# A change to a kernel

A Trainium2 kernel in raw Bass. Each change is traced through the code before it is run; then its result is given, and at the end why.

## The inputs

From the reference program:

~~~python
D_MODEL = 1024
BATCH = 1
SEQ = 1024
DEPTH = 1
DEC_BATCH = 8
DEC_SEQ = 4
PAST_LEN = 8192
PAGE_SIZE = 128
D_CONV = D_MODEL // 2
CONV_WIDTH = 31
GLA_HEADS = 4
GLA_DK = D_MODEL // 8
GLA_DV = D_MODEL // 4
GLA_RANK = 16
GLA_GATE_NORM = 16.0
GLA_CHUNK = 16
QK_W = GLA_HEADS * GLA_DK
V_W = GLA_HEADS * GLA_DV
N_GROUPS = 4
EXPERTS_PER_GROUP = 8
N_EXPERTS = N_GROUPS * EXPERTS_PER_GROUP
TOP_K = 2
D_EXPERT = D_MODEL // 2
ROUTE_BLOCK = 128
EPS = 1e-6
IN_SPLITS = (2 * D_CONV, QK_W, QK_W, V_W, V_W, GLA_RANK, D_MODEL, D_MODEL)
IN_WIDTH = sum(IN_SPLITS)
kernel_name = "hybrid_conv_gla_hiermoe_step"
_drawn_inputs = setup_inputs
def setup_inputs(seed: int = 0) -> dict:
    key = jax.random.key(seed)
    ks = jax.random.split(key, 32)
    f32 = jnp.float32
    nrm = lambda k, shape, s: jax.random.normal(k, shape, f32) * s
    L_ = DEPTH
    return {
        "x_prompt": nrm(ks[0], (BATCH, SEQ, D_MODEL), 1.0),
        "x_sample": nrm(ks[1], (DEC_BATCH, DEC_SEQ, D_MODEL), 1.0),
        "state_conv": nrm(ks[2], (L_, DEC_BATCH, CONV_WIDTH - 1, D_CONV), 0.5),
        "state_gla": nrm(ks[3], (L_, DEC_BATCH, GLA_HEADS, GLA_DK, GLA_DV), 0.3),
        "norm_mix": 1.0 + nrm(ks[4], (L_, D_MODEL), 0.02),
        "w_in": nrm(ks[5], (L_, D_MODEL, IN_WIDTH), D_MODEL ** -0.5),
        "b_gates": nrm(ks[6], (L_, 2 * D_MODEL), 0.02),
        "w_gla_gate_up": nrm(ks[7], (L_, GLA_RANK, QK_W), GLA_RANK ** -0.5),
        "b_gla_gate_up": nrm(ks[8], (L_, QK_W), 0.1),
        "conv_dw": nrm(ks[9], (L_, CONV_WIDTH, D_CONV), CONV_WIDTH ** -0.5),
        "conv_db": nrm(ks[10], (L_, D_CONV), 0.02),
        "conv_ln_g": 1.0 + nrm(ks[11], (L_, D_CONV), 0.02),
        "conv_ln_b": nrm(ks[12], (L_, D_CONV), 0.02),
        "w_conv_out": nrm(ks[13], (L_, D_CONV, D_MODEL), D_CONV ** -0.5),
        "gla_norm_g": 1.0 + nrm(ks[14], (L_, V_W), 0.02),
        "w_gla_out": nrm(ks[15], (L_, V_W, D_MODEL), V_W ** -0.5),
        "w_out": nrm(ks[16], (L_, D_MODEL, D_MODEL), D_MODEL ** -0.5),
        "norm_ffn": 1.0 + nrm(ks[17], (L_, D_MODEL), 0.02),
        "w_router_group": nrm(ks[18], (L_, D_MODEL, N_GROUPS), D_MODEL ** -0.5),
        "b_router_group": nrm(ks[19], (L_, N_GROUPS), 0.01),
        "w_router_expert": nrm(ks[20], (L_, D_MODEL, N_EXPERTS), D_MODEL ** -0.5),
        "b_router_expert": nrm(ks[21], (L_, N_EXPERTS), 0.01),
        "w_expert_gate": nrm(ks[22], (L_, N_EXPERTS, D_MODEL, D_EXPERT), D_MODEL ** -0.5),
        "w_expert_up": nrm(ks[23], (L_, N_EXPERTS, D_MODEL, D_EXPERT), D_MODEL ** -0.5),
        "w_expert_down": nrm(ks[24], (L_, N_EXPERTS, D_EXPERT, D_MODEL), D_EXPERT ** -0.5),
        "norm_final": 1.0 + nrm(ks[25], (D_MODEL,), 0.02),
    }
def setup_inputs(seed=0):
    import zlib
    import numpy as np
    out = dict(_drawn_inputs(seed))
    spreads = {}
    factors = {'b_gates': 4.414,
     'conv_ln_b': 12.061,
     'gla_norm_g': 14.589,
     'b_router_group': 13.693,
     'b_router_expert': 15.347,
     'norm_final': 22.025,
     'conv_db': 3.282,
     'conv_ln_g': 12.45,
     'norm_ffn': 4.253}
    for name, (base, spread) in spreads.items():
        noise = np.random.default_rng([zlib.crc32(name.encode()), seed]).standard_normal(out[name].shape)
        drawn = base * np.exp(spread * noise) if base else spread * noise
        out[name] = __import__('jax').numpy.asarray(drawn.astype(out[name].dtype))
    for name, factor in factors.items():
        out[name] = (out[name] * factor).astype(out[name].dtype)
    return out
~~~

## The kernel

This version passes the check below. Parts that the changes do not touch are left out, as marked.

~~~python
from contextlib import ExitStack
import concourse.bass as bass
from concourse import mybir
F32 = mybir.dt.float32
FR = mybir.dt.float32r
I32 = mybir.dt.int32
U32 = mybir.dt.uint32
I8 = mybir.dt.int8
ALU = mybir.AluOpType
ACT = mybir.ActivationFunctionType
AX_X = mybir.AxisListType.X
P = 128
# ... lines 13 to 16 left out
def hybrid_layer(nc, a, o):
    SEQ, D = a["x_prompt"].shape[1:]
    NB, NS = a["x_sample"].shape[:2]
    CW = a["conv_dw"].shape[1]
    DC = a["conv_dw"].shape[2]
    _, _, H, DK, DV = a["state_gla"].shape
# ... lines 23 to 27 left out
    S_T = NB * NS
    T = SEQ + S_T
    KC = D // P
    CC = DC // P
    FC = DE // P
    NCH = SEQ // P
    NT = NCH + 1
    BLK = T // 3
    LV = 7
# ... lines 37 to 39 left out
    PAD = CW - 1
    UP = PAD + SEQ
    US = PAD + NS
    UW = UP + NB * US
    assert D == 1024 and T % 3 == 0 and BLK <= 512 and DK == P and DV == 256 and DE == 512
# ... lines 45 to 60 left out
    with ctx:
# ... lines 62 to 82 left out
        O_Y = O_C + 4 * KC * T
        O_G = O_Y + 4 * CC * T
# ... lines 85 to 93 left out
        n_samples = at("n_samples", O_M + 8 * KB2, [P, KC, 2 * S_T], FR)
        mixT = at("mixT", O_A, [P, KC, T])
        uo = at("uo", O_C, [P, KC, T])
        ybuf = at("ybuf", O_Y, [P, CC, T])
        gwork = at("gwork", O_G, [P, LV * H * P])
# ... lines 99 to 148 left out
        wraw = [[at(f"wraw{s}_{KINDS[k]}", W_AT[s][k], [P, SLOT]) for k in range(3)] for s in range(2)]
        wL = [[at(f"wL{s}_{KINDS[k]}", W_AT[s][k], [P, SLOT], FR) for k in range(3)] for s in range(2)]
        wH = [at("wH_gate", O_A, [P, SLOT], FR), at("wH_up", O_A + R16, [P, SLOT], FR),
              at("wH_down", O_B, [P, SLOT], FR)]
        xeH = at("xeH", O_G, [P, 2, KC, P], FR)
        xeL = at("xeL", O_M + 4 * KB2, [P, 2, KC, P], FR)
        mtab = at("mtab", O_G + 2 * 4 * KC * P, [P, 4 * 256])
        hidTH = at("hidTH", O_Y + R16 // 2, [P, FC, P], FR)
        hidTL = at("hidTL", O_Y + R16 // 2 + KB2, [P, FC, P], FR)
        fbuf = at("fbuf", O_A, [P, 2, NT, D])
        def flat(t):
            n = len(t.shape)
            if n == 2:
                return t[:, :]
            if n == 3:
                return t[:, :, :].rearrange("p a b -> p (a b)")
            return t[:, :, :, :].rearrange("p a b c -> p (a b c)")
        qkb = [qkbuf[:, b] for b in range(2)]
        ggate = [flat(gwork)[:, T * b:T * (b + 1)] for b in range(2)]
        xt = [flat(uo)[:, D * t:D * (t + 1)] for t in range(NCH)] + [flat(ybuf)[:, 0:D]]
        xn = [vrbuf[:, b, :] for b in range(2)]
        xjunk = flat(ybuf)[:, 3 * D:4 * D]
        u = flat(uo)[:, 0:CC * UW].rearrange("p (c w) -> p c w", w=UW)
        oT = uo
# ... lines 173 to 178 stand in the diff
        newc = flat(gwork)[:, T:T + CC * NB * PAD].rearrange("p (c n) -> p c n", c=CC)
        sq = [flat(uo)[:, CC * UW + CC * BLK * b:CC * UW + CC * BLK * (b + 1)].rearrange("p (c t) -> p c t", c=CC)
              for b in range(2)]
        st = [stage[:, b, :] for b in range(2)]
        st3 = [flat(stage)[:, 512 * b:512 * (b + 1)] for b in range(4)]
        alow = alow_t[0:RANK, :]
        wup = flat(ybuf)[0:RANK, D:D + QK]
        nmix = onorm[:, :]
        prow = flat(kdn)[0:P, 0:P]
        dwrow = flat(kdn)[0:P, P:2 * P]
        scrow = [flat(ybuf)[:, 2 * D:2 * D + 512], flat(ybuf)[:, 2 * D + 512:3 * D]]
        vch = [vrbuf[:, b, :] for b in range(2)]
        rch = vrbuf[:, 2, :]
        s0buf = [s0_t[:, b, :] for b in range(4)]
        rp = flat(state)
        wr = rp[:, 0:KC * (NG + NE)].rearrange("p (k n) -> p k n", k=KC)
        br = rp[:, 288:324]
        iota_e, iota_g, upper = rp[:, 332:364], rp[:, 364:396], rp[:, 428:556]
        eps_t = small[:, 0:1]
        ss = [small[:, 1:2], small[:, 2:3]]
        rstd = [small[:, 3:4], small[:, 4:5]]
        ss4 = small[:, 5:9]
        rstd4 = small[:, 9:13]
        jidx = small[:, 13:14]
# ... lines 203 to 205 left out
        bk = [t[:, :] for t in banks]
# ... lines 207 to 233 left out
        vr_ready = sem("vr_ready")
        staged = sem("staged")
        spilled = [sem(f"spilled{b}") for b in range(3)]
# ... lines 237 to 243 left out
        conv_made = sem("conv_made")
        mean_var_ready = sem("mean_var_ready")
        centred_normed = sem("centred_normed")
        squared_std = sem("squared_std")
# ... lines 248 to 322 left out
        def rows(t):
            return P if t < NCH else S_T
# ... lines 325 to 330 left out
        NU = 3 * CC
# ... lines 332 to 334 left out
        VRJ = 4 * NT
        xg = [flat(stage)[:, D * b:D * (b + 1)] for b in range(2)]
        yo = [flat(ybuf)[:, D * b:D * (b + 1)] for b in range(2)]
        sgate = flat(ybuf)[:, 3 * D:3 * D + DE]
        hid = flat(ybuf)[:, 3 * D + DE:4 * D]
# ... lines 340 to 397 left out
        def load_w(sp, kind, e, s):
            w = a[("w_expert_gate", "w_expert_up", "w_expert_down")[kind]]
            if isinstance(e, int):
                src = w[0, e].rearrange("(p k) n -> p (k n)", p=P)
            else:
                src = w[0, bass.ds(e, 1)].rearrange("e (p k) n -> p (e k n)", p=P)
            sp.dma_start(wraw[s][kind][:, :], src).then_inc(mw_loaded[s][kind], 16)
        def lev_qem():
            return flat(gwork)[:, 0:NB * H * S_T].rearrange("p (b h t) -> p b h t", b=NB, h=H)
        def lev_kdm():
            return [flat(gwork)[:, 1024 + 512 * b:1536 + 512 * b] for b in range(2)]
        def new_state(dve, b):
# ... lines 410 to 412 left out
            for h in range(H):
                last = dve.scalar_tensor_tensor(
                    st[b % 2][:, h * DV:(h + 1) * DV], s0buf[b % 4][:, h * DV:(h + 1) * DV],
                    ebuf[:, h, b * NS + NS - 1:b * NS + NS], bk[h // 2][:, DV * (h % 2):DV * (h % 2 + 1)],
                    ALU.mult, ALU.add)
            last.then_inc(snew_made, 1)
        def pick(dve, t, r, mp):
            lg = bk[6]
            dve.tensor_tensor(gl[0:r, 0:NG], lg[0:r, 0:NG], br[0:r, 0:NG], ALU.add)
            dve.tensor_tensor(el[0:r, :], lg[0:r, NG:NG + NE], br[0:r, NG:NG + NE], ALU.add)
# ... lines 423 to 432 left out
            dve.tensor_tensor(el[0:r, :], el[0:r, :], off[0:r, :], ALU.add)
# ... lines 434 to 444 left out
            dve.tensor_tensor(mp[0:r, 2, :], mp[0:r, 0, :], mp[0:r, 1, :], ALU.add).then_inc(group_expert_pick, 1)
        def pair_weights(dve, t, r):
            dve.wait_ge(gsum_etop_made, 2 * t + 2)
            dve.reciprocal(psel[0:r, :], gsum[0:r, :])
            dve.tensor_scalar(sume[0:r, :], etop[0:r, :], 1.0, None, ALU.add)
# ... lines 450 to 476 left out
        def third(j):
            return slice(j * BLK, (j + 1) * BLK)
# ... lines 479 to 482 left out
        def vr_spilled(m):
            return 16 * ((2 * NU + m) // 3 + 1)
        def u_parts(c, n):
            b0 = 3 * (n % 2)
            t2 = SEQ - 2 * BLK
            return [(u[:, c, PAD:PAD + BLK], bk[b0][:, 0:BLK]),
                    (u[:, c, PAD + BLK:PAD + 2 * BLK], bk[b0 + 1][:, 0:BLK]),
                    (u[:, c, PAD + 2 * BLK:UP], bk[b0 + 2][:, 0:t2]),
                    (u[:, c, UP:UW].rearrange("p (b w) -> p b w", w=US)[:, :, PAD:US],
                     bk[b0 + 2][:, t2:BLK].rearrange("p (b s) -> p b s", s=NS))]
        block = ctx.enter_context(nc.Block())
        @block.sync
        def _(sp):
# ... lines 496 to 528 left out
            for b in range(3):
                sp.wait_ge(spilled[b], 16 * (2 * NU // 3))
# ... lines 531 to 534 left out
            for b in range(3):
                sp.wait_ge(spilled[b], 16 * ((2 * NU + VRJ) // 3))
# ... lines 537 to 551 left out
            load_qkb(0, slice(SEQ, T), S_T)
            load_v(0, slice(SEQ, T), S_T)
# ... lines 554 to 560 left out
            def load_wo(k):
                dst = wo_raw[k % 4][:, :] if k >= CC else wo_in[:, k, 0:D]
                sp.dma_start(dst, a["w_out"][0][k * P:(k + 1) * P, :]).then_inc(wo_loaded[k % 4], 16)
# ... lines 564 to 571 left out
            load_r(slice(SEQ, T), S_T)
# ... lines 573 to 658 left out
            for t in range(NT):
                sp.wait_ge(f_made, t + 1)
                dst = o["y_prompt"][0, t * P:t * P + P, :] if t < NCH else o["y_sample"].rearrange("b s d -> (b s) d")
                sp.dma_start(dst, fo[t][0:rows(t), :]).then_inc(f_out, 16)
# ... lines 663 to 665 left out
        def _(pool):
            pool.memset(ident[:, :], 0.0).then_inc(const_step, 1)
            pool.memset(mean_w[:, :], 1.0 / DC).then_inc(const_step, 1)
# ... lines 669 to 708 left out
            def spill_unit(w, x, h, j):
                pool.wait_ge(staged, NU * w + x + 1)
                pool.dma_start(qkb_scr[w, h, :, j * BLK:(j + 1) * BLK], st3[x % 3][:, 0:BLK]) \
                    .then_inc(spilled[x % 3], 16)
            for x in range(NU):
                spill_unit(0, x, x % CC, x // CC)
                if x == 5:
                    pool.wait_ge(xn_made, NT)
                    pool.dma_start(wal_raw[:, :, :], w_in[:, C_A:C_A + P].rearrange("(k p) n -> p k n", p=P)) \
                        .then_inc(early_loaded, 16)
                    pool.memset(u[:, :, 0:PAD], 0.0).then_inc(const_ready, 1)
            for h in range(H):
                pool.wait_ge(b_made, h + 1)
                pool.dma_start(qkb_scr[2, h], absz[h % 2]).then_inc(b_spilled[h % 2], 16)
            pool.wait_ge(u_made, CC)
            pool.wait_ge(sc_taken, 1)
            for b in range(2):
                pool.wait_ge(b_spilled[b], 16 * (H // 2))
            us = u[:, :, UP:UW].rearrange("p c (b w) -> p c b w", w=US)
            for c in range(CC):
                last = pool.tensor_copy(newc[:, c, :].rearrange("p (b w) -> p b w", w=PAD), us[:, c, :, NS:US])
            last.then_inc(newc_made, 1)
            for x in range(NU):
                spill_unit(1, x, x // 3, x % 3)
            def newc_store(x):
                pool.wait_ge(newc_staged, x + 1)
                dst = o["new_conv_prompt"][0, 0] if x == 0 else \
                    o["new_conv_sample"][0, 4 * x - 4:4 * x].rearrange("b w c -> (b w) c")
                pool.dma_start(dst, st3[3][0:PAD if x == 0 else 4 * PAD, :]).then_inc(state_out, 16)
            for m in range(VRJ):
# ... lines 739 to 745 stand in the diff
                    .then_inc(spilled[m % 3], 16)
                if m in NEWC_JOB:
                    newc_store(NEWC_JOB.index(m))
            pool.wait_ge(slab_done, 8)
            pool.memset(attn[:, :, :], 0.0).then_inc(const_ready, 1)
            with pool.Fori(0, NCH) as c:
                for k in range(2):
                    pool.wait_ge(gate_taken, c * 6 + (3 * k + 5))
                    pool.dma_start(gate_scr[bass.ds(c * 2 + k, 1)].rearrange("a p t -> (a p) t"), st[k]) \
                        .then_inc(st_spilled[k], 16)
            pool.wait_ge(s_made, NCH + 1)
            pool.dma_start(o["new_gla_prompt"][0, 0].rearrange("h k v -> k h v"), state[:, :, :]).then_inc(state_out, 16)
            for b in range(NB):
                pool.wait_ge(snew_made, b + 1)
                pool.dma_start(o["new_gla_sample"][0, b].rearrange("h k v -> k h v"),
                               st[b % 2][:, 0:D].rearrange("p (h v) -> p h v", h=H)).then_inc(snew_out[b % 2], 16)
            pool.wait_ge(state_out, 4 * 16)
            pool.dma_start(wr[:, :, 0:NG], a["w_router_group"][0].rearrange("(p k) n -> p k n", p=P)) \
                .then_inc(small_w, 16)
            pool.dma_start(wr[:, :, NG:NG + NE], a["w_router_expert"][0].rearrange("(p k) n -> p k n", p=P)) \
                .then_inc(small_w, 16)
            pool.dma_start(br[:, 0:NG], a["b_router_group"].broadcast_to([P, NG])).then_inc(small_w, 16)
            pool.dma_start(br[:, NG:NG + NE], a["b_router_expert"].broadcast_to([P, NE])).then_inc(small_w, 16)
            pool.wait_ge(oT_ready, NCH + 1)
# ... lines 770 to 812 left out
            def scatter(n):
# ... lines 814 to 816 left out
                pool.indirect_dma_start(out=h_scr, in_=yo[n % 2], in_offset=None,
                                        out_offset=bass.IndirectOffsetOnAxis(ap=lst_tok[:, n:n + 1], axis=0),
                                        bounds_check=T - 1, oob_is_err=False, compute_op=ALU.add) \
# ... lines 820 to 861 left out
        def _(pe):
            def mm(out, lhsT, rhs, start, stop, **kw):
                return pe.matmul(out, lhsT=lhsT, rhs=rhs, start=start, stop=stop, **kw)
# ... lines 865 to 873 left out
            def three(out, wh, wl, xh, xl, first, stop):
                mm(out, wh, xh, first, False)
                mm(out, wh, xl, False, False)
                return mm(out, wl, xh, False, stop)
            def packed(out, xhl, xh, wh, wl, first, stop):
                mm(out[0:2 * S_T, :], xhl, wh, first, False, skip_group_check=True)
                return mm(out[0:S_T, :], xh, wl, False, stop, skip_group_check=True)
# ... lines 881 to 884 left out
            def q_unit(x):
# ... lines 886 to 889 left out
                if x >= 4:
                    pe.wait_ge(staged, x - 3)
                by_token(bk[x % 4][:, 0:BLK], lambda k: slabH[0][:, k, cs], lambda k: slabL[0][:, k, cs], third(j)) \
# ... lines 893 to 900 left out
            for x in range(NU):
# ... lines 902 to 905 left out
            def project(n, unit):
                if n >= N_K + 2:
                    pe.wait_ge(staged, NU + 3 * (n - 1 - N_K))
                elif n >= 2:
                    pe.wait_ge(taken[n % 2], n // 2)
                else:
                    pe.wait_ge(staged, NU)
# ... lines 913 to 916 left out
            project(0, lambda out, j: by_token(out[:, 0:BLK], lambda k: walH[:, k, :], lambda k: walL[:, k, :], third(j)))
            pe.wait_ge(early_loaded, 16 * 5)
            for n in range(1, 1 + H + CC):
                if n in Z_JOB:
                    h = Z_JOB.index(n)
                    pe.wait_ge(taken[0], 1)
                    project(n, lambda out, j: mm(out[0:P, 0:BLK], wup[:, h * DK:(h + 1) * DK], alow[:, third(j)],
                                                 True, True))
                else:
                    c = B_JOB.index(n)
                    pe.wait_ge(low_made, split_part(1, c))
                    project(n, lambda out, j: by_token(out[:, 0:BLK], lambda k: slabH[1][:, k, c * P:(c + 1) * P],
                                                       lambda k: slabL[1][:, k, c * P:(c + 1) * P], third(j)))
            pe.drain().then_inc(slab_done, 1)
            for s in (2, 3):
                for c in range(CC):
                    n = (N_A, N_K)[s - 2] + c
                    pe.wait_ge(low_made, split_part(s, c))
                    project(n, lambda out, j: by_token(out[:, 0:BLK], lambda k: slabH[s % 2][:, k, c * P:(c + 1) * P],
# ... lines 936 to 945 left out
            pe.wait_ge(staged, 2 * NU)
            def newc_turned(x):
# ... lines 948 to 952 left out
                for c in range(CC):
                    if x == 0:
                        src, n = u[:, c, UP - PAD:UP], PAD
                    else:
                        src, n = newc[:, c, 4 * PAD * (x - 1):4 * PAD * x], 4 * PAD
                    last = pe.transpose(bk[6][0:n, c * P:(c + 1) * P], src, ident[:, :])
                last.then_inc(newc_T, 1)
            for m in range(VRJ):
                col, t = divmod(m, NT)
                s = 4 + col
                t0 = slice(t * P, (t + 1) * P)
                if t == 0:
                    pe.wait_ge(low_made, split_part(s, 3))
                if m >= 6:
                    pe.wait_ge(staged, 2 * NU + m - 5)
                for k in range(KC):
                    if t < NCH:
                        last = three(bk[m % 6], nTH[:, k, t0], nTL[:, k, t0], slabH[s % 2][:, k, :],
                                     slabL[s % 2][:, k, :], k == 0, k == KC - 1)
                    else:
                        last = packed(bk[m % 6], n_samples[:, k, :], n_samples[:, k, 0:S_T], slabH[s % 2][:, k, :],
                                      slabL[s % 2][:, k, :], k == 0, k == KC - 1)
                last.then_inc(vr_ready, 1)
                if t == NT - 1:
                    pe.drain().then_inc(slab_done, 1)
                if m in NEWC_JOB:
                    newc_turned(NEWC_JOB.index(m))
                if m in LN_JOB:
# ... lines 981 to 999 stand in the diff
            def gate_block(c, b, k, j, parts=range(KC)):
                g = k * 3 + j
                if parts[0] == 0:
                    pe.wait_ge(gate_taken, c * 6 + (g + 1))
                    if j == 0:
                        pe.wait_ge(low_made, c * 2 + (N_SLAB + k + 1))
                last = by_token(bk[g % 2][:, 0:BLK], lambda q: gateH[k][:, q, :], lambda q: gateL[2 * b + k][:, q, :],
                                third(j), parts)
                if parts[-1] == KC - 1:
                    last.then_inc(gate_ready, 1)
            def chunk(c, b, i):
                for j in range(3):
                    gate_block(c, b, 0, j)
                pe.wait_ge(prep_made, c + 1)
                pe.wait_ge(staged, 2 * NU + VRJ - 2)
                lv = lev.rearrange("p l (h t) -> p l h t", h=H)
                for l in range(LV + 2):
                    x = (LV + 2) * b + l
                    pe.wait_ge(lev_taken, c * (LV + 2) + (l + 1))
                    dst = bk[2 + x % 2]
                    for h in range(H):
                        if l < LV:
                            m = 64 >> l
                            right = lv[:, l, h, :].rearrange("p (n z i) -> p n z i", z=2, i=m)[:, :, 1, :]
                            last = mm(dst[:, 64 * h:64 * h + 64].rearrange("p (n i) -> p n i", i=m),
                                      lv[:, l, h, :], right, True, True)
                        elif l == LV:
                            last = mm(dst[:, P * h:P * h + P], qkb[b][:, 1, h, :], qkb[b][:, 0, h, :], True, True)
                        else:
                            last = pe.transpose(dst[:, P * h:P * h + P], kdT[:, h, :], ident[:, :])
# ... lines 1030 to 1033 left out
                pe.wait_ge(staged, 2 * NU + VRJ)
# ... lines 1035 to 1038 left out
                for h in range(H):
                    dst = bk[4 + h // 2][:, DV * (h % 2):DV * (h % 2 + 1)]
                    mm(dst, attn[:, h, :], vch[b][:, h * DV:(h + 1) * DV], True, False)
                    last = mm(dst, qe[:, h, :], state[:, h, :], False, True)
                last.then_inc(o_ready, 1)
                pe.wait_ge(lev_taken, c * (LV + 2) + (LV + 4))
                for h in range(H):
                    last = mm(bk[6 + h // 2][:, DV * (h % 2):DV * (h % 2 + 1)], kdn[:, h * P:(h + 1) * P],
# ... lines 1047 to 1062 left out
            R = S_T
            pe.wait_ge(prep_made, NCH + 1)
            for x, l in enumerate((LV - 2, LV - 1, LV)):
# ... lines 1066 to 1068 left out
                for h in range(H):
                    if l < LV:
                        w = lev.rearrange("p l (h t) -> p l h t", h=H)[:, l, h, 0:R]
                        right = w.rearrange("p (n z i) -> p n z i", z=2, i=m)[:, :, 1, :]
                        last = mm(bk[SAMPLE_BANKS[x]][0:R, 16 * h:16 * h + 16].rearrange("p (n i) -> p n i", i=m), w, right,
                                  True, True)
                    else:
                        last = mm(bk[SAMPLE_BANKS[x]][0:R, R * h:R * h + R], qkb[0][:, 1, h, 0:R], qkb[0][:, 0, h, 0:R],
# ... lines 1077 to 1086 left out
            for h in range(H):
                mm(bk[4 + h][0:R, 0:DV], attn[0:R, h, 0:R], vch[0][0:R, h * DV:(h + 1) * DV], True, False,
# ... lines 1089 to 1092 left out
            def conv_unit(u):
# ... lines 1094 to 1098 left out
                for k in range(CC):
                    last = three(bk[2 + u % 2][:, 0:BLK], cwH[:, k, cs], cwL[:, k, cs], yH[:, k, third(q)],
                                 yL[:, k, third(q)], k == 0, k == CC - 1)
                last.then_inc(conv_ready, 1)
            for b in range(NB):
                pe.wait_ge(s0_loaded[b % 4], 16 * (b // 4 + 1))
                s0 = s0buf[b % 4].rearrange("p (h v) -> p h v", h=H)
                for h in range(H):
                    last = mm(bk[4 + h][0:R, 0:DV], qem[:, b, h, :], s0[:, h, :], False, b == NB - 1,
# ... lines 1108 to 1113 left out
                for h in range(H):
                    last = mm(bk[h // 2][:, DV * (h % 2):DV * (h % 2 + 1)], kdm[b % 2][0:R, h * P:(h + 1) * P],
# ... lines 1116 to 1126 left out
            def gla_k(j, k, q):
                return three(bk[GLA_BANKS[j % 2][q]][:, 0:BLK], glH[j % 2][:, k, :], glL[j % 3][:, k, :],
# ... lines 1129 to 1173 left out
            def logits(t):
# ... lines 1175 to 1178 left out
                for k in range(KC):
                    last = mm(bk[6][0:r, 0:NG + NE], hnT[b][:, k, 0:r], wr[:, k, :], k == 0, k == KC - 1)
                last.then_inc(logit_ready, 1)
            def ranks(t):
                b, r = t % 2, rows(t)
                pe.wait_ge(group_expert_pick, 3 * t + 3)
                mm(bk[6][0:r, 64:64 + NE], upper[0:r, 0:r], mpick[b][0:r, 2, :], True, False)
                mm(bk[6][0:r, 64:64 + NE], ones[:, 0:r], macc[:, :], False, True).then_inc(rank_ready, 1)
            def list_pairs(t):
                r = rows(t)
                pe.wait_ge(w_hot_made, t + 1)
                for k in range(2):
                    last = mm(bk[7][:, 0:2 * NE], slot_hot[k][0:r, :], pair_hot[k][0:r, :], False, False,
                              skip_group_check=True)
                last.then_inc(w_listed, 1)
            def list_last(hots, c0):
                r = rows(NT - 1)
                for k in range(2):
                    last = mm(bk[7][:, c0:c0 + NE], slot_hot[k][0:r, :], hots[k][0:r, :], False, k == 1,
# ... lines 1198 to 1206 left out
            mm(bk[7][:, 0:2 * NE], ones[0:1, 0:P], ident[0:1, 1:1 + 2 * NE], True, False, skip_group_check=True)
# ... lines 1208 to 1238 left out
            mm(bk[5][:, 0:NE], ones[:, 0:P], macc[:, :], True, True).then_inc(count_ready, 1)
# ... lines 1240 to 1245 left out
            def mm3(out, left, right, first, stop):
                (lh, ll), (rh, rl) = left, right
                mm(out, lh, rh, first, False)
                mm(out, lh, rl, False, False)
                return mm(out, ll, rh, False, stop)
# ... lines 1251 to 1325 left out
        def _(act):
# ... lines 1327 to 1352 left out
            def slab_high(s, part):
# ... lines 1354 to 1358 left out
                elif s == 0:
                    act.wait_ge(rest_loaded, 16)
                f(slabH[s % 2][:, :, cs], slab_raw[s % 2][:, :, cs], ACT.Copy).then_inc(high_made, 1)
            def take_unit(w, x, src):
                if NU * w + x >= 3:
                    act.wait_ge(spilled[x % 3], 16 * ((NU * w + x) // 3))
                f(st3[x % 3][:, 0:BLK], src[:, 0:BLK], ACT.Copy, scale=float(DK) ** -0.5 if w == 0 else 1.0) \
                    .then_inc(staged, 1)
# ... lines 1367 to 1379 left out
            for x in range(NU):
# ... lines 1381 to 1389 left out
            for j in range(3):
                last = f(alow[:, j * BLK:(j + 1) * BLK], bk[j][0:RANK, 0:BLK], ACT.Copy)
            last.then_inc(taken[0], 1)
            for n in range(1, 1 + H + CC):
                act.wait_ge(proj_ready, n + 1)
                if n in B_JOB:
                    for dst, src in u_parts(B_JOB.index(n), n):
                        if n == B_JOB[0]:
                            act.wait_ge(xn_made, NT)
                        last = f(dst, src, ACT.Sigmoid)
# ... lines 1400 to 1406 left out
                for j in range(3):
                    last = f(absz[h % 2][:, j * BLK:(j + 1) * BLK], bk[3 * (n % 2) + j][:, 0:BLK], ACT.Abs,
# ... lines 1409 to 1416 left out
            f(n_samples[:, :, 0:S_T], nTH[:, :, SEQ:T], ACT.Copy)
            f(n_samples[:, :, S_T:], nTL[:, :, SEQ:T], ACT.Copy)
            for part in range(4):
                slab_high(3, part)
            for c in range(CC):
                n = N_K + c
                slab_high(4, c)
                act.wait_ge(proj_ready, n + 1)
                for j in range(3):
                    take_unit(1, 3 * c + j, bk[3 * (n % 2) + j])
            INV = 1.0 / GATE_NORM
            def level_factors(c, gate):
                for l in range(LV):
                    act.wait_ge(diff_made, c * (LV + 1) + (l + 1))
                    f(lev[:, l, :], lev[:, l, :], ACT.Exp, scale=INV).then_inc(exp_made, 1)
                    if l in (2, 5):
                        gate(l // 3)
            def last_factors(c, b):
                act.wait_ge(diff_made, c * (LV + 1) + (LV + 1))
                f(ebuf[:, :, :], qkb[b][:, 2, :, :], ACT.Exp, scale=INV).then_inc(exp_made, 1)
                f(kdT[:, :, :], kdT[:, :, :], ACT.Exp, scale=INV).then_inc(exp_made, 1)
            def gate_high(c, b, k, landed):
                act.wait_ge(gw_loaded[2 * b + k], landed)
                f(gateH[k][:, :, :], gate_raw[2 * b + k][:, :, :], ACT.Copy).then_inc(high_made, 1)
            for m in range(VRJ):
                col, t = divmod(m, NT)
                act.wait_ge(vr_ready, m + 1)
# ... lines 1444 to 1450 stand in the diff
                    f(st3[m % 3][0:S_T, :], bk[m % 6][0:S_T, :], ACT.Copy)
                    f(st3[3][0:S_T, :], bk[m % 6][S_T:2 * S_T, :], ACT.Copy).then_inc(staged, 1)
                if t in (1, 2, 3, 4) and col < 3:
                    slab_high(5 + col, t - 1)
                if m in (NEWC_JOB[0] + 1, NEWC_JOB[1] + 1, NEWC_JOB[2] + 1):
                    x = NEWC_JOB.index(m - 1)
                    n = PAD if x == 0 else 4 * PAD
                    act.wait_ge(newc_T, x + 1)
                    if x:
                        act.wait_ge(state_out, 16 * x)
                    if m > NT:
                        act.wait_ge(spilled[(NT - 1) % 3], vr_spilled(NT - 1))
                    f(st3[3][0:n, :], bk[6][0:n, :], ACT.Copy).then_inc(newc_staged, 1)
                if m in LN_JOB:
                    j = LN_JOB.index(m)
                    act.wait_ge(centred_normed, 2 * j + 1)
                    f(sq[j % 2], ybuf[:, :, j * BLK:(j + 1) * BLK], ACT.Square).then_inc(squared_std, 1)
                if m - 1 in LN_JOB:
                    act.wait_ge(mean_var_ready, 2 * LN_JOB.index(m - 1) + 2)
                    f(stdb[LN_JOB.index(m - 1)], bk[7][:, 0:BLK], ACT.Sqrt, bias=eps_t).then_inc(squared_std, 1)
                if m - 2 in LN_JOB:
                    j = LN_JOB.index(m - 2)
                    act.wait_ge(centred_normed, 2 * j + 2)
                    for c in range(CC):
                        v = ybuf[:, c, j * BLK:(j + 1) * BLK]
# ... lines 1476 to 1482 left out
            for b in range(3):
                act.wait_ge(spilled[b], 16 * ((2 * NU + VRJ) // 3))
            act.wait_ge(state_out, 3 * 16)
            def gate_out(c, k, j):
# ... lines 1487 to 1491 left out
                f(st[k][:, j * BLK:(j + 1) * BLK], bk[g % 2][:, 0:BLK], ACT.Identity,
                  bias=par[:, bass.ds(c * 2 + k, 1)]).then_inc(gate_taken, 1)
            R = S_T
# ... lines 1495 to 1532 left out
            def split_high(part, dst, src):
                assert HIGHS[split_high.n] == part
                split_high.n += 1
                f(dst, src, ACT.Copy).then_inc(high_made, 1)
            split_high.n = 0
            def evict_conv(u):
                j, q = divmod(u, 3)
                act.wait_ge(conv_ready, u + 1)
                f(mix_raw[:, j, third(q)], bk[2 + u % 2][:, 0:BLK], ACT.Copy).then_inc(conv_taken, 1)
# ... lines 1542 to 1556 left out
            for c in range(CC):
                split_high(f"y{c}", yH[:, c, :], ybuf[:, c, :])
# ... lines 1559 to 1707 left out
        def _(dve):
            def tt(out, x, y, op):
                return dve.tensor_tensor(out, x, y, op)
# ... lines 1711 to 1723 left out
            def norm_low(t):
# ... lines 1725 to 1727 left out
                for q in range(2):
                    last = tt(nTL[:, 4 * q:4 * q + 4, t0],
# ... lines 1730 to 1732 left out
            def slab_low(s, part):
                cs = slice(part * P, (part + 1) * P)
                dve.wait_ge(high_made, split_part(s, part))
                tt(slabL[s % 2][:, :, cs], slab_raw[s % 2][:, :, cs], slabH[s % 2][:, :, cs].bitcast(F32),
# ... lines 1737 to 1757 left out
            tt(walL[:, :, :], wal_raw[:, :, :], walH[:, :, :].bitcast(F32), ALU.subtract).then_inc(low_made, 1)
            for part in range(4):
                slab_low(1, part)
            for h in range(H):
# ... lines 1762 to 1766 left out
                for j in range(3):
                    dve.tensor_scalar(minz[:, j * BLK:(j + 1) * BLK], bk[3 * (n % 2) + j][:, 0:BLK], bias,
                                      0.0, ALU.add, ALU.min)
                dve.drain()
                dve.wait_ge(abs_ln_made, 2 * h + 2)
                tt(minz, minz, az, ALU.subtract).then_inc(taken[n % 2], 1)
                dve.drain()
                spans = [(c * P, P) for c in range(NCH)] + [(SEQ + b * NS, NS) for b in range(NB)]
                for t0, n_t in spans:
                    last = dve.tensor_tensor_scan(az[:, t0:t0 + n_t], ones[:, 0:n_t], minz[:, t0:t0 + n_t], 0.0,
                                                  ALU.mult, ALU.add)
# ... lines 1778 to 1782 left out
            for c in range(CC):
# ... lines 1784 to 1786 left out
                for dst, src in u_parts(c, n):
                    last = tt(dst, src, dst, ALU.mult)
# ... lines 1789 to 1793 left out
            for hf in range(2):
                for c in range(CC):
                    last = dve.tensor_copy(us[:, c, 4 * hf:4 * hf + 4, 0:PAD],
                                           bk[6 + hf][:, c * 4 * PAD:(c + 1) * 4 * PAD]
                                           .rearrange("p (b w) -> p b w", w=PAD))
            last.then_inc(sc_taken, 1)
            dve.drain()
            dve.wait_ge(const_ready, 3)
            dve.wait_ge(early_loaded, 16 * 5)
            ysamp = ybuf[:, :, SEQ:T].rearrange("p c (b s) -> p c b s", s=NS)
            for c in range(CC):
                tap, db = dwT[:, c:c + 1], par[:, 20 + c:21 + c]
                dve.tensor_scalar(ybuf[:, c, 0:SEQ], u[:, c, 0:SEQ], tap, db, ALU.mult, ALU.add)
                dve.tensor_scalar(ysamp[:, c], us[:, c, :, 0:NS], tap, db, ALU.mult, ALU.add)
            def taps(w0, w1):
                with dve.Fori(w0, w1) as w:
                    dve.drain()
                    for c in range(CC):
                        tap = dwT[:, bass.ds(w * CC + c, 1)]
                        dve.scalar_tensor_tensor(ybuf[:, c, 0:SEQ], u[:, c, bass.ds(w, SEQ)], tap, ybuf[:, c, 0:SEQ],
                                                 ALU.mult, ALU.add)
                        dve.scalar_tensor_tensor(ysamp[:, c], us[:, c, :, bass.ds(w, NS)], tap, ysamp[:, c],
                                                 ALU.mult, ALU.add)
            for s, (w0, w1) in zip((4, 5, 6, 7, None), ((1, 6), (6, 13), (13, 21), (21, 28), (28, CW))):
                taps(w0, w1)
# ... lines 1819 to 1830 stand in the diff
                tt(v, v, stdb[j].unsqueeze(1).broadcast_to([P, CC, BLK]), ALU.mult).then_inc(centred_normed, 1)
            def gate_low(c, b, k):
                dve.wait_ge(high_made, c * 2 + (N_SLAB + k + 1))
                tt(gateL[2 * b + k][:, :, :], gate_raw[2 * b + k][:, :, :], gateH[k][:, :, :].bitcast(F32),
                   ALU.subtract).then_inc(low_made, 1)
            for k in range(2):
                gate_low(0, 0, k)
            dve.sem_inc(lev_taken, 2)
            dve.sem_inc(oT_taken, 1)
            def halves(x, m, n_t=P):
                v = x.rearrange("p h (n z) -> p (h n) z", z=2 * m) if n_t == P else x
                return v[..., 0:m], v[..., m:2 * m], v[..., m - 1:m]
            def level_diffs(b, loaded):
                dve.wait_ge(chunk_loaded[b], loaded)
                B = qkb[b][:, 2, :, :]
                for l in range(LV):
                    m = 64 >> l
                    le, ri = lev_halves(l, m)
                    bl, br_, bm = halves(B, m)
                    mid = bm.broadcast_to([P, H * P // (2 * m), m])
                    tt(ri, br_, mid, ALU.subtract)
                    tt(le, mid, bl, ALU.subtract).then_inc(diff_made, 1)
            def key_diffs(b):
                B = qkb[b][:, 2, :, :]
                tt(kdT[:, :, :], B[:, :, P - 1:P].broadcast_to([P, H, P]), B, ALU.subtract).then_inc(diff_made, 1)
            def level_products(c, b):
                q, k = qkb[b][:, 0, :, :], qkb[b][:, 1, :, :]
                for l in range(LV):
# ... lines 1859 to 1861 left out
                    tt(ri, ri, halves(q, m)[1], ALU.mult)
                    tt(le, le, halves(k, m)[0], ALU.mult)
            def last_products(c, b):
                q, k = qkb[b][:, 0, :, :], qkb[b][:, 1, :, :]
                dve.wait_ge(exp_made, c * (LV + 2) + (LV + 2))
                tt(qe[:, :, :], q, ebuf[:, :, :], ALU.mult)
                tt(kdT[:, :, :], kdT[:, :, :], k, ALU.mult).then_inc(prep_made, 1)
# ... lines 1869 to 1873 left out
            def chunk(c, b, i, t0, nxt):
                for l in range(LV + 2):
                    x = (LV + 2) * b + l
                    src = bk[2 + x % 2]
                    dve.wait_ge(lev_ready, c * (LV + 2) + (l + 1))
                    settle(dve)
                    take_level(l, src, P)
                dve.wait_ge(ds_ready, c + 1)
                for h in range(H):
                    last = dve.scalar_tensor_tensor(state[:, h, :], state[:, h, :], ebuf[:, h, P - 1:P],
                                                    bk[6 + h // 2][:, DV * (h % 2):DV * (h % 2 + 1)],
                                                    ALU.mult, ALU.add)
# ... lines 1886 to 1904 left out
            def take_oT(ready, r, t0):
                dve.wait_ge(oT_ready, ready)
                for q in range(2):
                    last = tt(oT[:, 4 * q:4 * q + 4, t0],
# ... lines 1909 to 1914 left out
            def take_level(l, src, r):
                if l < LV:
                    m, n = 64 >> l, r // (2 * (64 >> l))
                    for h in range(H):
                        dst = attn[0:r, h, 0:r].rearrange("p (n z) -> p n z", z=2 * m)[:, :, m:2 * m]
                        last = dve.copy_predicated(
                            dst, masks[0:r, l * 64:l * 64 + r // 2].rearrange("p (n i) -> p n i", i=m),
                            src[0:r, h * (r // 2):(h + 1) * (r // 2)].rearrange("p (n i) -> p n i", i=m))
                    last.then_inc(lev_taken, 1)
                    dve.drain()
                elif l == LV:
                    for h in range(H):
                        last = dve.copy_predicated(attn[0:r, h, 0:r], masks[0:r, LV * 64:LV * 64 + r],
                                                   src[0:r, h * r:(h + 1) * r])
                    last.then_inc(lev_taken, 1)
                    dve.drain()
                else:
                    dve.tensor_copy(kdn[0:r, :], src[0:r, :]).then_inc(lev_taken, 1)
            R = S_T
            e0, l0 = NCH * (LV + 2), NCH * (LV + 2)
            def prepare_samples():
# ... lines 1936 to 1942 left out
                for l in (LV - 2, LV - 1):
                    m = 64 >> l
                    for h in range(H):
                        le, ri, _ = samp(samp_lev(l)[:, h:h + 1], m)
                        bl, br_, bm = samp(B[:, h:h + 1], m)
                        mid = bm[:, 0].broadcast_to([P, R // (2 * m), m])
                        tt(ri[:, 0], br_[:, 0], mid, ALU.subtract)
                        last = tt(le[:, 0], mid, bl[:, 0], ALU.subtract)
                    last.then_inc(diff_made, 1)
                for h in range(H):
                    bb = B[:, h, :].rearrange("p (n z) -> p n z", z=NS)
                    last = tt(kdT[:, h, 0:R].rearrange("p (n z) -> p n z", z=NS),
                              bb[:, :, NS - 1:NS].broadcast_to([P, NB, NS]), bb, ALU.subtract)
                last.then_inc(diff_made, 1)
                dve.memset(attn[0:R, :, 0:R], 0.0)
                dve.memset(flat(gwork)[:, 0:NB * H * R], 0.0)
                dve.drain()
                for x, l in enumerate((LV - 2, LV - 1)):
                    m = 64 >> l
                    dve.wait_ge(exp_made, e0 + x + 1)
                    for h in range(H):
                        le, ri, _ = samp(samp_lev(l)[:, h:h + 1], m)
                        ql, qr, _ = samp(q[:, h:h + 1], m)
                        kl, kr, _ = samp(k[:, h:h + 1], m)
                        tt(ri[:, 0], ri[:, 0], qr[:, 0], ALU.mult)
                        tt(le[:, 0], le[:, 0], kl[:, 0], ALU.mult)
                dve.wait_ge(exp_made, e0 + 4)
# ... lines 1970 to 1975 stand in the diff
            dve.memset(state[:, :, :], 0.0)
            dve.drain().then_inc(s_made, 1)
            last_products(0, 0)
            dve.wait_ge(const_ready, 4)
            with dve.Fori(0, NCH // 2 - 1) as i:
                for b in range(2):
                    chunk(dve.snap(i * 2 + b), b, i, bass.ds(i * 256 + b * P, P), i * 48 + 48 * (b + 1))
            for b in range(2):
                c = NCH - 2 + b
                chunk(c, b, NCH // 2 - 1, slice(c * P, (c + 1) * P), 48 * NCH // 2 if b == 0 else None)
            def split_low(part, dst, src, hi):
                assert LOWS[split_low.n] == part
                split_low.n += 1
                dve.wait_ge(high_made, high(part))
                tt(dst, src, hi.bitcast(F32), ALU.subtract).then_inc(low_made, 1)
            split_low.n = 0
            def y_low(c):
                split_low(f"y{c}", yL[:, c, :], ybuf[:, c, :], yH[:, c, :])
            def cw_low(j):
                cs = slice(j * P, (j + 1) * P)
                split_low(f"cw{j}", cwL[:, :, cs], cw_raw[:, :, cs], cwH[:, :, cs])
            def o_low(k):
                split_low(f"o{k}", oL[:, k, 0:SEQ], oT[:, k, 0:SEQ], oH[:, k, 0:SEQ])
            def samples_low(part, ks):
# ... lines 2000 to 2014 left out
            for b in range(NB):
# ... lines 2016 to 2027 left out
                elif b == 4:
# ... lines 2029 to 2049 left out
            def mix(j):
                dve.wait_ge(gla_ready, j + 1)
                for q in range(3):
                    tt(ggate[j % 2][:, third(q)], bk[((0, 1, 6), (7, 4, 5))[j % 2][q]][:, 0:BLK],
                       ggate[j % 2][:, third(q)], ALU.mult)
                dve.drain()
                tt(mix_raw[:, j, :], mix_raw[:, j, :], ggate[j % 2], ALU.add).then_inc(mixed, 1)
            for j in range(KC):
# ... lines 2058 to 2060 left out
                tt(mix_raw[:, j, :], mix_raw[:, j, :], st[j % 2], ALU.mult)
# ... lines 2062 to 2075 left out
            def add_h(t, hf):
                b, r = t % 2, rows(t)
                ps = slice(0, P) if t < NCH else slice(P - S_T, P)
# ... lines 2079 to 2084 left out
                last = tt(x, bk[2 * (t % 2) + hf][ps, :], x, ALU.add)
# ... lines 2086 to 2097 left out
            def place(t):
# ... lines 2099 to 2105 left out
                for k in range(2):
                    dve.tensor_tensor_reduce((junk, junk2)[k][0:r, :], rank, mpick[b][0:r, k, :], 1.0, 0.0,
                                             ALU.mult, ALU.add, slotf[0:r, k:k + 1])
# ... lines 2109 to 2112 left out
                dve.tensor_tensor(macc[0:r, :], macc[0:r, :], mpick[b][0:r, 2, :], ALU.add)
            def weigh(t):
                b, r = t % 2, rows(t)
                dve.scalar_tensor_tensor(slotf[0:r, :], eif[0:r, :], float(CAP), slotf[0:r, :], ALU.mult, ALU.add)
# ... lines 2117 to 2138 left out
            dve.tensor_scalar(lst_tok[:, 0:NE], bk[7][:, 0:NE], float(NO_PAIR), None, ALU.add).then_inc(lists_ready, 1)
            weigh(NT - 1)
            def weight_low(kind, n, s):
                parts = W_PARTS[kind]
                for q, cs in enumerate(parts):
                    dve.wait_ge(wH_made[kind], n * len(parts) + (q + 1))
                    tt(wL[s][kind][:, cs], wraw[s][kind][:, cs], wH[kind][:, cs].bitcast(F32), ALU.subtract) \
                        .then_inc(wL_made[kind], 1)
            def x_low(n, b):
                for q in range(2):
                    dve.wait_ge(xeH_made, n * 2 + (q + 1))
                    tt(xeL[:, b, 4 * q:4 * q + 4, :].rearrange("p k t -> p (k t)"), bk[q],
                       xeH[:, b, 4 * q:4 * q + 4, :].rearrange("p k t -> p (k t)").bitcast(F32), ALU.subtract) \
                        .then_inc(xe_made, 1)
            def hidden_low(n):
                dve.wait_ge(hidTH_made, n + 1)
                tt(hidTL[:, :, :].rearrange("p k t -> p (k t)"), bk[4],
                   hidTH[:, :, :].rearrange("p k t -> p (k t)").bitcast(F32), ALU.subtract).then_inc(hidT_made, 1)
            def dve_block(n, b, nxt, more, first=False):
                if not first:
                    hidden_low(n - 1)
                def hidden():
                    dve.wait_ge(sg_made, n + 1)
                    dve.wait_ge(eu_done, n + 1)
                    tt(hid, bk[3], sgate, ALU.mult).then_inc(hid_made, 1)
# ... lines 2164 to 2190 left out
            tt(eb(m_flag), c3, eb(m_th), ALU.is_gt)
            dve.drain()
            dve.tensor_tensor_scan(m_rank, m_one, m_flag, 0.0, ALU.mult, ALU.add)
# ... lines 2194 to 2196 left out
            tt(m_eq, m_eq, m_flag, ALU.mult)
            dve.drain()
            dve.tensor_tensor_reduce(m_val, m_eq, m_base, 1.0, 0.0, ALU.mult, ALU.add, m_out[:, 0:1])
            dve.drain()
            dve.tensor_tensor_reduce(m_val, m_eq, m_e, 1.0, 0.0, ALU.mult, ALU.add, m_out[:, 1:2])
# ... lines 2202 to 2259 left out
~~~

## The check

Each version is built for the chip and then run in the instruction-level simulator with its race detector on. The run must end, and the outputs must be finite and agree with the reference within bounds. A version can fail by a data race, a semaphore race, a deadlock, NaN or inf, wrong values, a read of memory that it has not written, or a refusal by the build. The simulator fills memory that was never written with NaN and refuses most reads of bytes that still belong to an earlier tile.

## Change 1, to the kernel above

~~~diff
--- before.py
+++ after.py
@@ -173,6 +173,7 @@
         lev = flat(gwork).rearrange("p (l n) -> p l n", l=LV)
         absz = [flat(gwork)[:, T * b:T * (b + 1)] for b in range(2)]
         minz = flat(gwork)[:, 2 * T:3 * T]
+        ysum = flat(gwork)[:, 2 * T:2 * T + 2 * BLK].rearrange("p (c t) -> p c t", c=2)
         dwT = flat(gwork)[:, 3 * T:3 * T + CW * CC]
         mean_w = flat(gwork)[:, 3 * T + CW * CC:3 * T + CW * CC + P]
         stdb = [flat(gwork)[:, BLK * j:BLK * (j + 1)] for j in range(3)]
@@ -739,7 +740,7 @@
                 col, t = divmod(m, NT)
                 pool.wait_ge(staged, 2 * NU + m + 1)
                 src = st3[m % 3][0:rows(t), :]
-                if t == NCH:
+                if t == NCH and m < VRJ - 1:
                     pool.tensor_tensor(src, src, st3[3][0:S_T, :], ALU.add)
                     pool.drain()
                 pool.dma_start(vr_scr[col // 2, t * P:t * P + rows(t), (col % 2) * 512:(col % 2) * 512 + 512], src) \
@@ -981,19 +982,14 @@
                     j = LN_JOB.index(m)
                     if j == 0:
                         pe.wait_ge(newc_staged, 3)
-                        pe.wait_ge(conv_made, 1)
                     else:
                         pe.wait_ge(centred_normed, 2 * j - 1)
-                    for c in range(CC):
-                        last = mm(bk[6][:, 0:BLK], mean_w[:, :], ybuf[:, c, j * BLK:(j + 1) * BLK],
-                                  c == 0, c == CC - 1)
-                    last.then_inc(mean_var_ready, 1)
+                    pe.wait_ge(conv_made, 2 * j + 1)
+                    mm(bk[6][:, 0:BLK], mean_w[:, :], ysum[:, 0, :], True, True).then_inc(mean_var_ready, 1)
                 if m - 1 in LN_JOB:
                     j = LN_JOB.index(m - 1)
-                    pe.wait_ge(squared_std, 2 * j + 1)
-                    for c in range(CC):
-                        last = mm(bk[7][:, 0:BLK], mean_w[:, :], sq[j % 2][:, c, :], c == 0, c == CC - 1)
-                    last.then_inc(mean_var_ready, 1)
+                    pe.wait_ge(conv_made, 2 * j + 2)
+                    mm(bk[7][:, 0:BLK], mean_w[:, :], sq[j % 2][:, 0, :], True, True).then_inc(mean_var_ready, 1)
             pe.wait_ge(centred_normed, 5)
             pe.wait_ge(squared_std, 6)
             pe.wait_ge(staged, 2 * NU + VRJ - 4)
@@ -1444,7 +1440,7 @@
                 act.wait_ge(spilled[m % 3], 16 * ((2 * NU + m) // 3))
                 if t < NCH:
                     f(st3[m % 3], bk[m % 6], ACT.Copy if m < VRJ // 2 else ACT.Silu).then_inc(staged, 1)
-                else:
+                elif m < VRJ - 1:
                     act.wait_ge(state_out, 16 * sum(x < m for x in NEWC_JOB))
                     if col:
                         act.wait_ge(spilled[(m - NT) % 3], vr_spilled(m - NT))
@@ -1819,12 +1815,21 @@
                 for part in range(4):
                     if s is not None:
                         slab_low(s, part)
-            dve.drain().then_inc(conv_made, 1)
+            dve.drain()
+            def sum_channels(src, dst):
+                tt(dst[:, 0:2, :], src[:, 0:2, :], src[:, 2:4, :], ALU.add)
+                dve.drain()
+                tt(dst[:, 0, :], dst[:, 0, :], dst[:, 1, :], ALU.add).then_inc(conv_made, 1)
+            sum_channels(ybuf[:, :, 0:BLK], ysum)
             for j in range(3):
                 dve.wait_ge(mean_var_ready, 2 * j + 1)
                 v = ybuf[:, :, j * BLK:(j + 1) * BLK]
                 mean = bk[6][:, 0:BLK].unsqueeze(1).broadcast_to([P, CC, BLK])
                 tt(v, v, mean, ALU.subtract).then_inc(centred_normed, 1)
+                dve.wait_ge(squared_std, 2 * j + 1)
+                sum_channels(sq[j % 2], sq[j % 2])
+                if j < 2:
+                    sum_channels(ybuf[:, :, (j + 1) * BLK:(j + 2) * BLK], ysum)
                 dve.wait_ge(squared_std, 2 * j + 2)
                 dve.reciprocal(stdb[j], stdb[j])
                 dve.drain()
@@ -1970,6 +1975,12 @@
                 tt(qe[:, :, 0:R], q, ebuf[:, :, 0:R], ALU.mult)
                 tt(kdT[:, :, 0:R], kdT[:, :, 0:R], k, ALU.mult).then_inc(prep_made, 1)
             level_diffs(0, 48)
+            m = VRJ - 1
+            dve.wait_ge(vr_ready, m + 1)
+            dve.wait_ge(spilled[m % 3], 16 * ((2 * NU + m) // 3))
+            dve.tensor_copy(st3[m % 3][0:S_T, :], bk[m % 6][0:S_T, :])
+            dve.drain()
+            tt(st3[m % 3][0:S_T, :], bk[m % 6][S_T:2 * S_T, :], st3[m % 3][0:S_T, :], ALU.add).then_inc(staged, 1)
             level_products(0, 0)
             dve.wait_ge(slab_done, 8)
             key_diffs(0)
~~~

### Trace

1. The diff in order.
 - `ysum`: a view of `gwork`, columns 2T to 2T+2·BLK.
 - Pool: the add for `t == NCH` is skipped when `m == VRJ - 1`.
 - PE: the four-matmul mean and variance groups on banks 6 and 7 become one matmul each. The waits become `conv_made` 2j+1 and 2j+2, and the `squared_std` wait goes.
 - Act: the sample eviction is skipped for the last job.
 - DVE: `sum_channels` on `ysum` and `sq`, six increments of `conv_made`.
 - DVE: after `level_diffs(0, 48)` it evicts job 35 from bank 5 into `st3[2]` and increments `staged`.

2. Constants: T=1056, BLK=352, NCH=8, NT=9, CC=4, NU=12, VRJ=36. `gwork` holds 3584 columns. `ysum` covers 2112..2815, `newc` 1056..2015, `stdb` 0..1055, `dwT` 3168..3291 and `mean_w` 3292..3419. The only overlap in that list is with `minz` (2112..3167), whose printed writers and readers are DVE's, with many drains between. `lev` overlaps too, but `level_diffs` comes later.

3. Are the sums right? The first add gives c0+c2 and c1+c3, then `dve.drain()`, then the second add gives all four. `mean_w` holds 1/512, and 128 partitions times 4 groups is 512 channels. For `sq`, `dst[:, 0:2, :]` is exactly `src[:, 0:2, :]`, so each element is read at its own place. The reader of row 0 waits for the increment on the second add. Both matmuls use start and stop True on 352 fp32 columns, within one bank. Values agree apart from rounding order.

4. `conv_made` by hand. DVE increments: ysum0→1, sq0→2, ysum1→3, sq1→4, ysum2→5, sq2→6. PE waits: mean 1, 3, 5 and variance 2, 4, 6. One engine increments it, so each printed wait names one producer. Waiters in left-out lines cannot be judged.

5. Is `ysum` overwritten while PE reads it? `sum_channels(ybuf[... j+1 ...], ysum)` follows `dve.wait_ge(mean_var_ready, 2 * j + 1)`, which is the increment of the mean matmul j. It closes for j=0 and j=1; j=2 writes none. The `ybuf` block j+1 was written before the drain ahead of the loop. `lev` is overwritten only after `squared_std` 6, which follows mean and variance 2.

6. Removed wait `squared_std, 2j+1` on PE: it also protected bank 7, because variance j+1 must follow Sqrt j. Variance 1 now waits for `conv_made` 4, which DVE gives after `squared_std` 3, so Sqrt 0 (count 2) is complete. `sq[0]` is rewritten by Act at j=2 after `centred_normed` 5. DVE reached that after mean 2, which PE issued after variance 0. Closed.

7. Does the new LN cycle lock? At j=0: PE mean (needs 1), DVE centres, Act squares, DVE sums (2) and goes straight on to 3, PE variance, Act Sqrt, DVE reciprocal. Each link needs only earlier ones. The middle trip has the same shape, and the last omits only the `ysum` sum.

8. The moved eviction. Job 35 uses bank 5 and `st3[2]`. DVE waits for `vr_ready` 36, then for `spilled[2]` ≥ 16·19 = 304. Units n=2,5,...,56 number 19, and n=56 is job 32, the last user of `st3[2]`. The slot is free. Pool's DMA for job 35 waits for `staged` 60, and Act later waits for 320 on all three `spilled`. PE writes bank 5 again only after `staged` 2·NU+VRJ = 60.

9. Legality: the copy reads PSUM partitions 0..31. The add reads PSUM 32..63 and SBUF 0..31. The Trainium skill's page on VectorE concerns two SBUF inputs in different quadrants, and its PSUM page allows one tensor input from PSUM; here there is one of each. A drain separates copy and add. `add_h` likewise takes `bk[...][ps, :]` with ps at 96. The old path used Copy on samples even for m ≥ 18, so no Silu is lost.

10. Does the move deadlock? DVE stands at `vr_ready` 36 after finishing LN. PE's job 35 needs `staged` 24+35−5 = 54, which is Act's job 29. `level_diffs(0, 48)` comes first and needs the q, k, b loads. SP's first group of waits, 16·8, covers exactly those spills, and the 320 group comes after. The load lines themselves are left out; `chunk_loaded` rising by 48 per chunk fits three loads. Act's remaining waits at m=35 need nothing from the new block.

11. Does `staged` now have two writers that can swap? Act gives counts up to 59, DVE gives one. DVE's own waits prove only job 32 staged: `spilled[2]` 304 means 57. If Act's jobs 33 and 34 were outstanding, DVE's increment could make 58 and Pool's wait for job 33 would pass early. What else orders DVE after Act's job 34?

12. Two earlier DVE waits matter. `squared_std` 6 is Act's Sqrt in iteration LN_JOB[2]+1, issued after that iteration's eviction. If LN_JOB[2] is 33, job 34 is staged before it. The `m - 2` branch permits 33 as the largest value, and LN starts late, after `slab_low(7)` and the last taps. The second is `gate_low`'s wait for `high_made` N_SLAB+k+1, met by `gate_high(0, 0, k)` on Act. If that stands after Act's job loop, it orders all 35 evictions first. It cannot stand inside `level_factors(0)`, since DVE waits for it before its first `diff_made`. Both the values of `LN_JOB` and the place of that `gate_high` are left out.

13. PE's `staged` 58 before bank 3 is reused follows `prep_made` 1, hence DVE's increment too. `last_products` waits for `exp_made` from Act's `last_factors`, whose call for chunk 0 is left out. The earlier wait for 56 is safe: DVE adds only when Act has reached 57.

14. Weighing. The summing change closes in buffers, counts and values. The one real exposure is the shared `staged` semaphore: a semaphore race at Pool's waits for 58 and 59 if DVE is not ordered after Act's job 34. The printed waits leave it unproved, and either of two plausible placements closes it. The riskiest new access is the DVE write of `st3[2]`, closed by `dve.wait_ge(spilled[m % 3], ...)` at 304. A pass is more likely than not, with a semaphore race as the main alternative.

Verdict before the run: it passes the check (chance of passing: 66 in 100).

### Result

The version failed with a semaphore race.

~~~text
SemaphoreRace: DVE (I-11610) increments semaphore 144:staged from 59 to 60 and is not ordered after Pool (I-1741)'s wait for it >= 59, which can be met by Activation (I-9583) (incremented it to 59) and also by this update: on hardware the wait may pass after either.
~~~

## Trying a fix

Steps 11 and 14 found this fault. Activation's 59 is job 34, Pool's wait is `2 * NU + m + 1` for it, and DVE's 60 is the moved job 35. DVE needs `staged` 59 before its increment, which covers Pool's wait for 58 too.

~~~diff
--- before.py
+++ after.py
@@ -1978,4 +1978,5 @@
             m = VRJ - 1
             dve.wait_ge(vr_ready, m + 1)
+            dve.wait_ge(staged, 2 * NU + m)
             dve.wait_ge(spilled[m % 3], 16 * ((2 * NU + m) // 3))
             dve.tensor_copy(st3[m % 3][0:S_T, :], bk[m % 6][0:S_T, :])
~~~

The new wait is for 24 + 35 = 59, all from Act, so DVE's increment follows every one that an earlier wait counted. The risk is a cycle: Act must reach job 34 without a result that DVE gives later. The normalisation and `level_diffs(0, 48)` stand before the wait; only a left-out Act wait on `key_diffs` inside the job loop could lock, which is unlikely. A second fault may still be hidden. Chance of passing: 88 in 100.

The patched version passed the check.

The pass confirms that waiting for `staged` 59 cures the race without a deadlock; it was not run on a chip. The wait also stands before the copy, so the copy gives up its overlap with job 34. Placed between `dve.drain()` and the `tt`, it would still order the increment. The forecast's "only a left-out Act wait on `key_diffs`" guesses at left-out lines: a wait inside the loop on any later DVE result could lock too.

## Why change 1 failed

An increment that a wait did not count is safe when it is ordered after that wait, or after the increments that the wait counted. The moved eviction had neither order: `vr_ready` shows PE's progress, and the guard on `st3[2]` reaches back only to job 32.

In the passing kernel Activation made both increments, in its own order.

On a chip, harm requires DVE to increment before Activation's job 34. Pool could then send `st3[1]` before it is written. The run showed the order 59, then 60. Harm is unclear and was not run.

The trace in hindsight. Step 11 asked the right question: what orders DVE after Activation's job 34. Such an order is enough, as the patched version's pass shows. Step 12 looked for it in the unprinted place of `gate_high` and the unprinted values of `LN_JOB`, and said that both are left out. Step 14 then let the danger go: it counted them as "either of two plausible placements closes it" and forecast a pass. The run did not bear that out.

The printed lines held no such order. Both waits of the new block had been counted and fell short, and step 10 had tied `level_diffs(0, 48)` to the q, k and b loads, which need SP's first group of waits but not the 320 group. With no printed order for the waits for 58 and 59, the forecast should have been the semaphore race.

The closures of the sums, `conv_made`, bank 7 and the operands agree with the patched version's pass. No second fault was named.

To carry over. When one increment of a counted semaphore moves to another engine, name a printed wait that places it behind every wait for a lower count, or behind the increments which those waits count. A wait for the preceding count of the same semaphore does this; a guard on the slot's previous user reaches only that older job.
